# A change to a kernel

A Trainium2 kernel in raw Bass. Each change is traced through the code before it is run; then its result is given, and at the end why.

## The inputs

From the reference program:

~~~python
D_MODEL = 1024
BATCH = 1
SEQ = 512
DEPTH = 2
N_MIXERS = 2
QK_DIM = 64
V_DIM = 2 * QK_DIM
N_HEADS = D_MODEL // V_DIM
ROPE_DIM = QK_DIM // 4
ROPE_THETA = 500000.0
Q_BLOCK = 128
POOL_WINDOWS = (2, 4, 8, 16)
N_POOL_GROUPS = len(POOL_WINDOWS)
POOL_GROUP = D_MODEL // N_POOL_GROUPS
D_FF = 4 * D_MODEL
EPS = 1e-6
LAMBDA_STD = 0.1
kernel_name = "hybrid_diffattn_multiscale_pool_encoder"
_drawn_inputs = setup_inputs
def setup_inputs(seed: int = 0) -> dict:
    key = jax.random.key(seed)
    ks = jax.random.split(key, 20)
    n_attn = (DEPTH + N_MIXERS - 1) // N_MIXERS
    n_pool = DEPTH // N_MIXERS
    f32 = jnp.float32
    nrm = lambda k, shape, s: jax.random.normal(k, shape, f32) * s
    x = jax.random.normal(ks[0], (BATCH, SEQ, D_MODEL), f32)
    offsets = jax.random.randint(ks[1], (BATCH, 1), 0, 4096, dtype=jnp.int32)
    positions = (offsets + jnp.arange(SEQ, dtype=jnp.int32)[None, :]).astype(jnp.int32)
    return {
        "x": x,
        "positions": positions,
        "norm_mix": 1.0 + nrm(ks[2], (DEPTH, D_MODEL), 0.05),
        "norm_mlp": 1.0 + nrm(ks[3], (DEPTH, D_MODEL), 0.05),
        "attn_w_qkv": nrm(ks[4], (n_attn, D_MODEL, 3 * D_MODEL), D_MODEL ** -0.5),
        "attn_w_o": nrm(ks[5], (n_attn, N_HEADS * V_DIM, D_MODEL), (N_HEADS * V_DIM) ** -0.5),
        "attn_q_gain": 1.0 + nrm(ks[6], (n_attn, QK_DIM), 0.05),
        "attn_k_gain": 1.0 + nrm(ks[7], (n_attn, QK_DIM), 0.05),
        "attn_lam_q1": nrm(ks[8], (n_attn, QK_DIM), LAMBDA_STD),
        "attn_lam_k1": nrm(ks[9], (n_attn, QK_DIM), LAMBDA_STD),
        "attn_lam_q2": nrm(ks[10], (n_attn, QK_DIM), LAMBDA_STD),
        "attn_lam_k2": nrm(ks[11], (n_attn, QK_DIM), LAMBDA_STD),
        "attn_sub_gain": 1.0 + nrm(ks[12], (n_attn, V_DIM), 0.05),
        "pool_w": nrm(ks[13], (n_pool, N_POOL_GROUPS, POOL_GROUP, POOL_GROUP), POOL_GROUP ** -0.5),
        "pool_scale": 0.5 + nrm(ks[14], (n_pool, D_MODEL), 0.05),
        "mlp_w1": nrm(ks[15], (DEPTH, D_MODEL, D_FF), D_MODEL ** -0.5),
        "mlp_w2": nrm(ks[16], (DEPTH, D_FF, D_MODEL), D_FF ** -0.5),
    }
def setup_inputs(seed=0):
    import zlib
    import numpy as np
    out = dict(_drawn_inputs(seed))
    spreads = {}
    factors = {'attn_lam_k1': 8.0, 'attn_lam_q2': 8.0}
    for name, (base, spread) in spreads.items():
        noise = np.random.default_rng([zlib.crc32(name.encode()), seed]).standard_normal(out[name].shape)
        drawn = base * np.exp(spread * noise) if base else spread * noise
        out[name] = __import__('jax').numpy.asarray(drawn.astype(out[name].dtype))
    for name, factor in factors.items():
        out[name] = (out[name] * factor).astype(out[name].dtype)
    return out
~~~

## The kernel

This version passes the check below. Parts that the changes do not touch are left out, as marked.

~~~python
import math
from contextlib import ExitStack
import numpy as np
import concourse.bass as bass
from concourse import mybir
F32 = mybir.dt.float32
F32R = mybir.dt.float32r
I32 = mybir.dt.int32
ALU = mybir.AluOpType
ACT = mybir.ActivationFunctionType
AX = mybir.AxisListType
P = 128
D = 1024
# ... lines 14 to 16 left out
VD = 128
NH = D // VD
# ... lines 19 to 27 left out
BANK = 512
SLAB = 8 * BANK
PIECE = SLAB // 4
FB = 512
# ... lines 32 to 126 left out
def build_trunk(nc, x, positions, norm_mix, norm_mlp, w_qkv, w_o, q_gain, k_gain, lam_q1, lam_k1,
                lam_q2, lam_k2, sub_gain, pool_w, pool_scale, w1, w2, out):
    ctx = ExitStack()
    with ctx:
# ... lines 131 to 138 left out
        def sb(name, shape, dt=F32):
            t = at(name, shape, dt, cursor[0])
            cursor[0] += size(shape)
            return t
# ... lines 143 to 152 left out
        def sem(name):
            return ctx.enter_context(nc.semaphore(name))
        raw = [sb(f"raw{k}", [P, PIECE]) for k in range(4)]
# ... lines 156 to 164 left out
        qkT0 = [sb(f"qkT{part}0", [P, 2, S], F32R) for part in ("_hi", "_lo")]
# ... lines 166 to 199 left out
        u_part_lo = {A11: a11_lo[:], A12: u_lo[:, 2:4, early], A22: u_lo[:, 2:4, later]}
        u_part_lo |= {n: s_lo[:, k, :, :] for k, n in enumerate(S_ORDER)}
        aT_hi, aT_lo, p0, p1, oc, osq, qkT1_hi, qkT1_lo = inside(
            scratch, ("aT_hi", [P, 2, S], F32R), ("aT_lo", [P, 2, S], F32R),
            ("p0", [P, 2, S], F32), ("p1", [P, 2, S], F32),
            ("oc", [P, 2, S], F32), ("osq", [P, S], F32),
            ("qkT1_hi", [P, 2, S], F32R), ("qkT1_lo", [P, 2, S], F32R))
        qkT_hi, qkT_lo = [qkT0[0], qkT1_hi], [qkT0[1], qkT1_lo]
        probs = [p0, p1]
        x_sq, lam_in, lam_t, ropet, in_rows, pos_rows, posi = inside(
            scratch, ("x_sq", [P, NT, D], F32),
            ("lam_in", [P, 4, QK], F32), ("lam_t", [P, 2, QK], F32), ("ropet", [P, 16, NT * HALF], F32),
            ("in_rows", [P, P], F32), ("pos_rows", [P, P], F32), ("posi", [P, P], I32))
        qs0, qs1, qs2, qs3, qsq0, qsq1, rt0, rt1 = inside(
            x_region, *[(f"qs{k}", [P, S], F32) for k in range(4)], ("qsq0", [P, S], F32), ("qsq1", [P, S], F32),
            ("rt0", [P, 2 * NT, ROPE], F32), ("rt1", [P, 2 * NT, ROPE], F32))
        qs, qsq, rt = [qs0, qs1, qs2, qs3], [qsq0, qsq1], [rt0, rt1]
        (val1,) = inside(x_region, ("val1", [P, 2, NT, BANK], F32R))
        val = [val0, val1]
        ident = sb("ident", [P, P])
        ones = sb("ones", [P, P])
        rope_c = [sb(f"rope_c{n}", [P, NT, ROPE]) for n in "qk"]
        rope_s = [sb(f"rope_s{n}", [P, NT, ROPE]) for n in "qk"]
        minus_half = sb("minus_half", [P, 8])
        gcol = sb("gcol", [P, 4, NC])
        in_col = sb("in_col", [P, NC])
        qk_col = sb("qk_col", [P, 2])
        sub_col = sb("sub_col", [P, 1])
        neg_lam = sb("neg_lam", [P, 1])
        lam_e = sb("lam_e", [P, 4])
        in_ss = sb("in_ss", [P, NT])
        in_v = sb("in_v", [P, NT])
        in_r = sb("in_r", [P, NT])
        st_v = sb("st_v", [P, 8])
        st_r = sb("st_r", [P, 8])
        qk_ss = sb("qk_ss", [P, 2, 8])
        qk_v = sb("qk_v", [P, 2, 8])
        qk_r = sb("qk_r", [P, 2, 8])
        nmax = sb("nmax", [P, 2, 2])
        lsum = sb("lsum", [P, STEPS, 2])
        rl1 = sb("rl1", [P, 2])
        mixc = sb("mixc", [P, 2, 1])
        o_ss = sb("o_ss", [P, NT])
        o_sq = sb("o_sq", [P, NT])
        o_v = sb("o_v", [P, NT])
        o_r = sb("o_r", [P, NT])
        posf = sb("posf", [P, NT])
        inv_freq = sb("inv_freq", [P, HALF])
        rope_g = sb("rope_g", [P, 2, ROPE])
        assert cursor[0] <= nc.sbuf_usable_end, (cursor[0], nc.sbuf_usable_end)
        pair = [ctx.enter_context(nc.psum_tensor(f"pair{k}", [P, 2, BANK], F32)) for k in range(2)]
        bank = [pair[k // 2][:, k % 2, :] for k in range(4)]
        bank += [ctx.enter_context(nc.psum_tensor(f"bank{k}", [P, BANK], F32)) for k in range(4, 8)]
        x_loaded = [sem(f"x_loaded{k}") for k in range(NT)]
        in_rows_loaded = sem("in_rows_loaded")
        pos_rows_ready = sem("pos_rows_ready")
        in_col_turned = sem("in_col_turned")
        pos_turned = sem("pos_turned")
        in_col_known = sem("in_col_known")
        pos_known = sem("pos_known")
        pos_loaded = sem("pos_loaded")
        rope_loaded = sem("rope_loaded")
        lam_loaded = sem("lam_loaded")
        gains_loaded = sem("gains_loaded")
        raw_loaded = [sem(f"raw_loaded{k}") for k in range(4)]
        stored = [sem(f"stored{k}") for k in range(4)]
        w_hi_done = sem("w_hi_done")
        w_lo_done = sem("w_lo_done")
        consts = sem("consts")
        cols_filled = sem("cols_filled")
        cols_ready = sem("cols_ready")
        sq_done = sem("sq_done")
        v_done = sem("v_done")
        r_done = sem("r_done")
        y_kept = sem("y_kept")
        x_summed = sem("x_summed")
        x_added = sem("x_added")
        x_in_turned = sem("x_in_turned")
        h_hi_done = sem("h_hi_done")
        h_lo_done = sem("h_lo_done")
        proj_done = sem("proj_done")
        qk_copied = sem("qk_copied")
        qk_squared = sem("qk_squared")
        qk_v_done = sem("qk_v_done")
        qk_r_done = sem("qk_r_done")
        qk_ready = sem("qk_ready")
        v_hi_done = sem("v_hi_done")
        v_lo_done = sem("v_lo_done")
        rope_reduced = sem("rope_reduced")
        rope_act = sem("rope_act")
        rope_ready = sem("rope_ready")
        lam_act = sem("lam_act")
        lam_exp = sem("lam_exp")
        scored = sem("scored")
        max_done = sem("max_done")
        exp_done = sem("exp_done")
        mix_rooted = sem("mix_rooted")
        mix_known = sem("mix_known")
        a_done = sem("a_done")
        turned = sem("turned")
        turn_kept = sem("turn_kept")
        turn_lo_done = sem("turn_lo_done")
        side_turned = sem("side_turned")
        side_kept = sem("side_kept")
        side_lo_done = sem("side_lo_done")
        pv_done = sem("pv_done")
        o_kept = sem("o_kept")
        o_squared = sem("o_squared")
        o_v_done = sem("o_v_done")
        o_normed = sem("o_normed")
        wo_ready = sem("wo_ready")
        wo_added = sem("wo_added")
        y_ready = sem("y_ready")
        y_added = sem("y_added")
        w2_loaded = {n: sem(f"w2_loaded_{n}") for n in PIECES}
        t_done = sem("t_done")
        w2_hi_done = sem("w2_hi_done")
        w2_lo_done = sem("w2_lo_done")
        up_piece = sem("up_piece")
        u_done = sem("u_done")
        s_done = sem("s_done")
        u_hi_done = sem("u_hi_done")
        xt_turned = sem("xt_turned")
        xt_added = sem("xt_added")
        xo_turned = sem("xo_turned")
        xo_added = sem("xo_added")
        n_hi = sem("n_hi")
        n_lo = sem("n_lo")
        n_squared = sem("n_squared")
        n_summed = sem("n_summed")
        n_stat = sem("n_stat")
        pool_rest = sem("pool_rest")
        pool_total = sem("pool_total")
        n_v = sem("n_v")
        n_r = sem("n_r")
        n_diag = sem("n_diag")
        n_spread = sem("n_spread")
        n_rbc = sem("n_rbc")
        h1_ready = sem("h1_ready")
        z_done = sem("z_done")
# ... lines 340 to 368 left out
        def turn_dst(what, n):
            if what == "map":
                return aT_hi[:, n % 2, :], aT_lo[:, n % 2, :]
# ... lines 372 to 400 left out
        def _(sp):
# ... lines 402 to 456 left out
            for k in range(2):
                sp.wait_ge(y_added, y_at(2 * NB - 1) + NU + k)
                half = slice(k * BANK // 2, (k + 1) * BANK // 2)
                sp.dma_start(ov[:, t, nh * BANK + half.start:nh * BANK + half.stop], sum_part((t, nh))[:, half])\
# ... lines 461 to 464 left out
        def _(pool):
# ... lines 466 to 487 left out
            def round_to(dst, src, scale=1.0):
                link(g.tensor_scalar(dst, src, scale, MAGIC, ALU.mult, ALU.add))
                link(g.tensor_scalar(dst, dst, -MAGIC, None, ALU.add))
# ... lines 491 to 494 left out
            def axpy(dst, c, a, b, scaled=T[12]):
                link(g.tensor_scalar(scaled, a, c, None, ALU.mult))
                link(g.tensor_tensor(dst, scaled, b, ALU.add))
            def angle_digits():
                pool.wait_ge(pos_known, 1)
                link(g.tensor_tensor(ang.rearrange("p (t i) -> p t i", i=HALF),
                                     posf[:].unsqueeze(2).to_broadcast([P, NT, HALF]),
                                     inv_freq[:].unsqueeze(1).to_broadcast([P, NT, HALF]), ALU.mult))
# ... lines 503 to 506 left out
            def fraction(dst, count, unit):
                frac = unit / TWO_PI
                c_a, c_b = split12(frac - round(frac))
                link(g.tensor_scalar(dst, count, c_a, None, ALU.mult))
# ... lines 511 to 513 left out
            def angle_turns():
                link(g.tensor_tensor(turns_, turns_, T[11], ALU.add))
# ... lines 516 to 521 left out
            def angle_reduced():
# ... lines 523 to 526 left out
                for n, shift in enumerate((0.0, math.pi / 2)):
                    link(g.tensor_scalar(T[n], low, shift, None, ALU.add))
# ... lines 529 to 531 left out
            def rope_tables():
                pool.wait_ge(rope_act, 1)
                pool.wait_ge(rope_loaded, 16 * 2)
                for n in range(2):
                    for table, src in ((rope_s[n], T[2]), (rope_c[n], T[3])):
                        sv = src.rearrange("p (t i) -> p t i", i=HALF)
                        for hf in range(2):
                            gb = rope_g[:, n:n + 1, hf * HALF:(hf + 1) * HALF].to_broadcast([P, NT, HALF])
                            link(g.tensor_tensor(table[:, :, hf * HALF:(hf + 1) * HALF], sv, gb, ALU.mult))
# ... lines 541 to 547 left out
            def qk_square(n):
# ... lines 549 to 551 left out
                g.tensor_tensor(qsq[n % 2][:], qs[n % 4][:], qs[n % 4][:], ALU.mult).then_inc(qk_squared, 1)
            def qk_root(n):
# ... lines 554 to 557 left out
                if n >= 2 * NT:
                    link(root)
                    half, which, t = n // 8, n // 4 % 2, n % 4
                    r = qk_r[:, n % 2, :].rearrange("p (h m) -> p h m", m=2).unsqueeze(3).to_broadcast([P, 4, 2, QK])
                    dst = qkn[:, 4 * half:4 * half + 4, which, t, :].rearrange("p h (m d) -> p h m d", m=2)
                    root = g.tensor_tensor(dst, qs[n % 4][:].rearrange("p (h m d) -> p h m d", h=4, m=2), r, ALU.mult)
# ... lines 564 to 569 left out
            for i in range(LAST + 1):
                if i >= 7 and (i - 7) % NT == 0:
# ... lines 572 to 575 left out
                    g.tensor_tensor(osq[:], oc[:, h % 2, :], oc[:, h % 2, :], ALU.mult).then_inc(o_squared, 1)
                if i >= 8 and (i - 8) % NT == 0:
# ... lines 578 to 580 left out
                    o_tile = oc[:, h % 2, :].rearrange("p (t d) -> p t d", t=NT)
                    g.tensor_tensor(o_tile, o_tile, o_r[:].unsqueeze(2).to_broadcast([P, NT, VD]), ALU.mult)\
                        .then_inc(o_normed, 1)
                for c in range(NC):
                    if X_ADDED[c] == i:
                        pool.wait_ge(y_kept, c + 1)
                        pool.wait_ge(x_summed, c + 1)
                        g.tensor_tensor(y_part[:, c, :], y_part[:, c, :], x_kept[:, c, :], ALU.add).then_inc(x_added, 1)
                    if X_SUMMED[c] == i:
                        pool.wait_ge(proj_done, NT * WO0)
                        g.tensor_tensor(x_kept[:, c, :], f32(hT_hi[:, c, :]), f32(hT_lo[:, c, :]), ALU.add)\
# ... lines 592 to 598 left out
            def norm_sums(m):
                for c in range(SUMMED[m]):
# ... lines 601 to 608 left out
                    g.tensor_tensor(nsum[:], first_sum, nsq[:, c % 4, :], ALU.add).then_inc(n_summed, 1)
# ... lines 610 to 632 left out
            def band(gi):
# ... lines 634 to 651 left out
                for t in (0, 1, NT - 1):
                    b0, b1, cols = reach(t)
                    part_f, part_hi = band_f[:, band_tile(t), cols], band_hi[:, gi, band_tile(t), cols]
                    link(g.tensor_tensor(part_f, part_f, inv_cnt[:, b0:b1], ALU.mult))
                    link(g.tensor_copy(part_hi, part_f))
                    if t in (0, NT - 1):
                        link(g.tensor_tensor(band_lo[:, gi, t // (NT - 1), cols], part_f, f32(part_hi), ALU.subtract))
# ... lines 659 to 682 left out
        def _(act):
# ... lines 684 to 686 left out
            def split_hi(s, k, slot):
                act.wait_ge(raw_loaded[k], s * 16 + 16)
                wait_used(act, s - 2)
                if s >= WO0:
                    a.activation(w_hi[slot][:, k * PIECE:(k + 1) * PIECE], raw[k][:], ACT.Copy).then_inc(w_hi_done, 1)
                    return
                for c in range(2):
                    cols = slice(c * BANK, (c + 1) * BANK)
                    last = a.activation(w_hi[slot][:, k * PIECE + c * BANK:k * PIECE + (c + 1) * BANK], raw[k][:, cols],
                                        ACT.Copy, scale=in_col[:, 2 * k + c:2 * k + c + 1])
                last.then_inc(w_hi_done, 1)
            def w1_hi(b, k):
# ... lines 699 to 703 left out
                a.activation(w_hi[0][:, k * PIECE:(k + 1) * PIECE], raw[k][:], ACT.Copy).then_inc(w_hi_done, 1)
            def pool_w_hi(k):
                act.wait_ge(raw_loaded[k], POOLS * 16 + 16)
                act.wait_ge(y_ready, y_at(NB - 1))
                a.activation(pw_hi[:, k, :], raw[k][:, 0:2 * GW], ACT.Copy).then_inc(w_hi_done, 1)
            def w2_hi(b, n):
# ... lines 710 to 722 left out
                a.activation(b_hi[home][:], w2_raw[n][:], ACT.Copy).then_inc(w2_hi_done, 1)
            def h_hi(n):
                t, half = n // 2, n % 2
                act.wait_ge(x_in_turned, n + 1)
                a.activation(hT_hi[:, 4 * half:4 * half + 4, t * P:(t + 1) * P],
                             bank[4 + n % 4][:].rearrange("p (c t) -> p c t", c=4), ACT.Copy)\
# ... lines 729 to 746 left out
            def qk_copy(n, src, tile):
# ... lines 748 to 752 left out
                a.activation(qs[n % 4][:], src[:], ACT.Copy, scale=in_r[:, n % NT:n % NT + 1]).then_inc(qk_copied, 1)
            def v_hi_part(half, t, src, tile):
                act.wait_ge(proj_done, tile + 1)
                if half:
                    act.wait_ge(qk_ready, 4 * NT)
                a.activation(val[half][:, 0, t, :], src[:], ACT.Copy, scale=in_r[:, t:t + 1]).then_inc(v_hi_done, 1)
            def keep_turn(what, n):
                hi, _ = turn_dst(what, n)
                if what == "map":
# ... lines 762 to 764 left out
                    a.activation(hi, turn_bank(what, n)[:], ACT.Copy).then_inc(turn_kept, 1)
# ... lines 766 to 769 left out
                a.activation(hi, turn_bank(what, n)[:], ACT.Copy, scale=turn_scale(what)).then_inc(side_kept, 1)
# ... lines 771 to 775 left out
                                          (q_gain, k_gain)[n][ROPE:QK].rearrange("(p a) -> p a", a=1))\
                                .then_inc(gains_loaded, 16)
                        return
                    if n == 2:
                        act.dma_start(sub_col[:], sub_gain.rearrange("(p a) -> p a", a=1)).then_inc(gains_loaded, 16)
                    for k in (2 * n - 4, 2 * n - 3):
                        act.dma_start(gcol[:, k, :], (norm_mlp[0], norm_mix[1], norm_mlp[1], pool_scale)[k]
                                      .rearrange("(c p) -> p c", p=P)).then_inc(gains_loaded, 16)
            for s in range(AHEAD):
                for t in range(NT):
                    if s == 1 and t < 2:
                        split_hi(2, 2 * t, 0)
                        split_hi(2, 2 * t + 1, 0)
                    if s == 2:
                        split_hi(3, t, 1)
                    if s == 0 and t == 2:
                        act.wait_ge(rope_reduced, 1)
                        a.activation(ropet[:, 2:4, :], ropet[:, 0:2, :], ACT.Sin).then_inc(rope_act, 1)
                    if s == 1:
                        if t == 0:
                            act.wait_ge(cols_filled, 1)
                        late_columns(t)
                    tile = NT * s + t
                    if PROJ[s][0] < 2:
                        qk_copy(tile, bank[tile % 4], tile)
                    else:
                        v_hi_part(0, t, bank[tile % 4], tile)
                        if t == 1:
                            act.wait_ge(cols_ready, 1)
                            keep_turn("q", 0)
                        if t == 2:
                            keep_turn("k", 0)
                if s == 1:
                    act.wait_ge(lam_exp, 1)
                    a.activation(lam_e[:, 0:2], lam_e[:, 2:4], ACT.Exp).then_inc(lam_act, 1)
            def exps(i):
                if i >= 2:
                    act.wait_ge(turned, i - 1)
                for m in range(2):
                    act.wait_ge(max_done, 2 * i + m + 1)
                    a.activation(probs[i % 2][:, m, :], bank[m][:], ACT.Exp,
                                 bias=nmax[:, i % 2, m:m + 1],
                                 accum_out=lsum[:, i, m:m + 1]).then_inc(exp_done, 1)
            for i in range(LAST + 1):
                for f in range(F_Y, F_END):
                    if TAKE[f] == i:
                        c = f - F_Y
                        act.wait_ge(x_summed, c + 1)
                        act.wait_ge(wo_ready, c + 1)
                        a.activation(y_part[:, c, :], bank[6 + f % 2][:], ACT.Copy).then_inc(y_kept, 1)
                if 2 <= i < STEPS + 2:
                    keep_turn("map", i - 2)
                if i < STEPS:
                    exps(i)
                if i in EXTRA:
                    keep_turn(*EXTRA[i])
                for f in range(F_Y):
                    if TAKE[f] == i and f < F_V:
                        qk_copy(2 * NT + f, bank[6 + f % 2], NT * AHEAD + f)
                    elif TAKE[f] == i:
                        v_hi_part(1, f - F_V, bank[6 + f % 2], NT * AHEAD + f)
                for s, steps in SPLIT.items():
                    for k in range(4):
                        if steps[k] == i:
                            split_hi(s, k, s % 2)
            def norm_tile(m, c):
                norm_hi(m, c)
                norm_square(m, c)
            def norm_ready(m, c):
                done, count = ((wo_added, 0), (xt_added, 0), (pool_added, 0))[m]
                act.wait_ge(done, count + c + 1)
            def norm_hi(m, c):
                norm_ready(m, c)
                a.activation(hT_hi[:, c, :], xT[:, c, :], ACT.Copy, scale=gcol[:, m, c:c + 1]).then_inc(n_hi, 1)
            def norm_square(m, c):
                norm_ready(m, c)
                if c >= 4:
                    act.wait_ge(n_summed, ADDED[m] + max(1, c - 4))
                elif m:
                    act.wait_ge(n_stat, NT * m)
                a.activation(nsq[:, c % 4, :], xT[:, c, :], ACT.Square).then_inc(n_squared, 1)
            for c in range(NC):
                norm_tile(0, c)
            def spread_copy(m):
                act.wait_ge(n_spread, m + 1)
                a.activation(r_bc[:], bank[(6 + 4 * m) % 8][:], ACT.Copy).then_inc(n_rbc, 1)
# ... lines 862 to 864 left out
            def part_hi(b, n):
# ... lines 866 to 869 left out
                a.activation(u_part_hi[n], u_part[n], ACT.Copy).then_inc(u_hi_done, 1)
            def norm_diag(layer):
                act.wait_ge(n_r, 2 * layer + 1)
                for t in range(NT):
                    a.activation(diag[:, t * P:(t + 1) * P], ident[:], ACT.Copy, scale=st_r[:, t:t + 1]).then_inc(n_diag, 1)
# ... lines 875 to 918 left out
            def plain_up(b):
# ... lines 920 to 926 left out
                for f in range(CH):
                    square(b, f)
                    act.wait_ge(u_done, b * CH + f + 1)
                    a.activation(u_hi[:, f, :], u_raw[:, f, :], ACT.Copy).then_inc(u_hi_done, 1)
# ... lines 931 to 944 left out
            def pool_hi(gi):
# ... lines 946 to 948 left out
                for t in range(NT):
                    a.activation(zn_hi[:, gi % 2, t, :],
                                 bank[(2 * gi + t // 2 + 4) % 8][:, t % 2 * GW:(t % 2 + 1) * GW],
                                 ACT.Copy, scale=st_r[:, t:t + 1]).then_inc(zn_hi_done, 1)
# ... lines 953 to 968 left out
        def _(dve):
# ... lines 970 to 976 left out
            def h_lo(n):
                t, half = n // 2, n % 2
                dve.wait_ge(h_hi_done, n + 1)
                dst = slice(4 * half, 4 * half + 4), slice(t * P, (t + 1) * P)
                v.tensor_tensor(hT_lo[:, dst[0], dst[1]], bank[4 + n % 4][:].rearrange("p (c t) -> p c t", c=4),
                                f32(hT_hi[:, dst[0], dst[1]]), ALU.subtract).then_inc(h_lo_done, 1)
            def split_lo(s, k, slot):
                dve.wait_ge(w_hi_done, s * 4 + (k + 1))
                if s >= WO0:
                    cols = slice(k * PIECE, (k + 1) * PIECE)
                    v.tensor_tensor(w_lo[slot][:, cols], raw[k][:], f32(w_hi[slot][:, cols]), ALU.subtract)\
                        .then_inc(w_lo_done, 1)
                    return
                for c in range(2):
                    cols = slice(k * PIECE + c * BANK, k * PIECE + (c + 1) * BANK)
                    last = v.scalar_tensor_tensor(w_lo[slot][:, cols], raw[k][:, c * BANK:(c + 1) * BANK],
                                                  in_col[:, 2 * k + c:2 * k + c + 1], f32(w_hi[slot][:, cols]),
                                                  ALU.mult, ALU.subtract)
# ... lines 995 to 1013 left out
            def input_squares(t):
                dve.wait_ge(x_loaded[t], 16)
                v.tensor_tensor_reduce(out=x_sq[:, t, :], in0=x_nat[:, t, :], in1=x_nat[:, t, :], scale=1.0, scalar=0.0,
                                       op0=ALU.mult, op1=ALU.add, accum_out=in_ss[:, t:t + 1]).then_inc(sq_done, 1)
# ... lines 1018 to 1034 left out
            v.tensor_scalar(in_v[:], in_ss[:], 1.0 / D, EPS, ALU.mult, ALU.add).then_inc(v_done, 1)
            def finish_columns():
                dve.wait_ge(lam_act, 1)
                link(v.tensor_tensor(neg_lam[:], lam_e[:, 1:2], lam_e[:, 0:1], ALU.subtract))
                link(v.tensor_scalar(neg_lam[:], neg_lam[:], -LAMBDA_INIT, None, ALU.add))
                dve.wait_ge(gains_loaded, 16 * 9)
                link(v.tensor_scalar(sub_col[:], sub_col[:], 1.0 - LAMBDA_INIT, None, ALU.mult))
                v.tensor_scalar(qk_col[:, 0:1], qk_col[:, 0:1], 1.0 / math.sqrt(QK), None, ALU.mult)\
                    .then_inc(cols_ready, 1)
            def qk_sum(n):
# ... lines 1045 to 1047 left out
                link(v.tensor_reduce(qk_ss[:, n % 2, :], qsq[n % 2][:].rearrange("p (g d) -> p g d", d=QK), AX.X, ALU.add))
                v.tensor_scalar(qk_v[:, n % 2, :], qk_ss[:, n % 2, :], 1.0 / QK, EPS, ALU.mult, ALU.add)\
                    .then_inc(qk_v_done, 1)
            def qk_norm(n):
                half, which, t = n // 8, n // 4 % 2, n % 4
                dve.wait_ge(qk_r_done, n + 1)
                full, turn = [P, 4, 2, QK], [P, 4, 2, ROPE]
                r = qk_r[:, n % 2, :].rearrange("p (h m) -> p h m", m=2).unsqueeze(3).to_broadcast(full)
                cos_t = rope_c[which][:, t, :].unsqueeze(1).unsqueeze(1).to_broadcast(turn)
                sin_t = rope_s[which][:, t, :].unsqueeze(1).unsqueeze(1).to_broadcast(turn)
                dst = qkn[:, 4 * half:4 * half + 4, which, t, :].rearrange("p h (m d) -> p h m d", m=2)
                if n < 2 * NT:
                    link(v.tensor_tensor(dst, qs[n % 4][:].rearrange("p (h m d) -> p h m d", h=4, m=2), r, ALU.mult))
# ... lines 1061 to 1063 left out
                link(v.tensor_tensor(rc, dst[:, :, :, 0:ROPE], cos_t, ALU.mult))
                link(v.tensor_tensor(rs, dst[:, :, :, 0:ROPE], sin_t, ALU.mult))
                link(v.tensor_tensor(dst[:, :, :, 0:HALF], rc[:, :, :, 0:HALF], rs[:, :, :, HALF:ROPE], ALU.subtract))
                last = v.tensor_tensor(dst[:, :, :, HALF:ROPE], rc[:, :, :, HALF:ROPE], rs[:, :, :, 0:HALF], ALU.add)
                last.then_inc(qk_ready, 1)
            def v_lo_part(half, t, src):
                dve.wait_ge(v_hi_done, NT * half + t + 1)
                v.scalar_tensor_tensor(val[half][:, 1, t, :], src[:], in_r[:, t:t + 1], f32(val[half][:, 0, t, :]),
                                       ALU.mult, ALU.subtract)\
                    .then_inc(v_lo_done, 1)
            def turn_lo(what, n):
# ... lines 1075 to 1080 left out
                dve.wait_ge(side_kept, SIDE_NO[what, n] + 1)
                v.scalar_tensor_tensor(lo, src, turn_scale(what), f32(hi), ALU.mult, ALU.subtract)\
                    .then_inc(side_lo_done, 1)
            for t in range(NT):
                split_lo(1, t, 1)
            dve.wait_ge(lam_loaded, 16 * 4)
            lam_sum = [v.tensor_tensor_reduce(out=lam_t[:, n, :], in0=lam_in[:, 2 * n, :],
                                              in1=lam_in[:, 2 * n + 1, :], scale=1.0, scalar=0.0,
                                              op0=ALU.mult, op1=ALU.add,
                                              accum_out=lam_e[:, 2 + n:3 + n]) for n in range(2)]
            lam_sum[1].then_inc(lam_exp, 1)
            for s in range(AHEAD):
                for t in range(NT):
                    n = NT * s + t
                    if s == 1 and t < 2:
                        split_lo(2, 2 * t, 0)
                        split_lo(2, 2 * t + 1, 0)
                    if s == 2:
                        split_lo(3, t, 1)
                    if n < 2 * NT:
                        qk_sum(n)
                    if 1 <= n <= 2 * NT:
                        qk_norm(n - 1)
                    if n >= 2 * NT:
                        v_lo_part(0, t, bank[n % 4])
                    if n == 2 * NT:
                        turn_lo("q", 0)
                    if n == 2 * NT + 2:
                        turn_lo("k", 0)
                if s == 1:
                    finish_columns()
            def maxima(i):
                dve.wait_ge(scored, i + 1)
                if i >= 2:
                    dve.wait_ge(exp_done, 2 * (i - 1))
                for m in range(2):
                    v.tensor_reduce(nmax[:, i % 2, m:m + 1], bank[m][:], AX.X, ALU.max, negate=True).then_inc(max_done, 1)
            def o_keep(n):
                h, pair = divmod(n, 2)
                dve.wait_ge(pv_done, 2 * n + 2)
                if h >= 2 and pair == 0:
                    dve.wait_ge(side_turned, SIDE_NO["o", h - 2] + 1)
                v.tensor_reduce(oc[:, h % 2, 2 * pair * VD:(2 * pair + 2) * VD].rearrange("p (t d) -> p t d", t=2),
                                bank[5][:].rearrange("p (t m d) -> p t d m", t=2, m=2), AX.X, ALU.add)\
                    .then_inc(o_kept, 1)
            def mix_root(i):
                dve.wait_ge(exp_done, 2 * i + 2)
                v.reciprocal(rl1[:, i % 2:i % 2 + 1], lsum[:, i, 1:2]).then_inc(mix_rooted, 1)
            def mix_factor(i):
                dve.wait_ge(mix_rooted, i + 1)
                v.scalar_tensor_tensor(mixc[:, i % 2, :], lsum[:, i, 0:1], neg_lam[:, 0:1], rl1[:, i % 2:i % 2 + 1],
                                       ALU.mult, ALU.mult).then_inc(mix_known, 1)
            def combine(i):
                q = i % 2
                dve.wait_ge(mix_known, i + 1)
                v.scalar_tensor_tensor(probs[q][:, 0, :], probs[q][:, 1, :], mixc[:, q, :], probs[q][:, 0, :],
                                       ALU.mult, ALU.add).then_inc(a_done, 1)
            for i in range(LAST + 1):
                if i - 1 in EXTRA:
                    turn_lo(*EXTRA[i - 1])
                for f in range(F_V, F_Y):
                    if TAKE[f] + 1 == i:
                        v_lo_part(1, f - F_V, bank[6 + f % 2])
                if i >= 5 and i % 2 and (i - 5) // 2 < 2 * NH:
                    o_keep((i - 5) // 2)
                if 1 <= i <= STEPS:
                    mix_root(i - 1)
                if i < STEPS:
                    maxima(i)
                if 1 <= i <= STEPS:
                    mix_factor(i - 1)
                if 2 <= i < STEPS + 2:
                    turn_lo("map", i - 2)
                if 1 <= i <= STEPS:
                    combine(i - 1)
                if i >= 7 and (i - 7) % NT == 0:
                    h = (i - 7) // NT
                    mine = lsum[:, NT * h:NT * h + NT, 0]
                    v.scalar_tensor_tensor(o_sq[:], mine, EPS, mine, ALU.mult, ALU.mult)
                    dve.wait_ge(o_squared, h + 1)
                    link(v.tensor_reduce(o_ss[:], osq[:].rearrange("p (t d) -> p t d", t=NT), AX.X, ALU.add))
                    if h:
                        dve.wait_ge(o_normed, h)
                    v.scalar_tensor_tensor(o_v[:], o_ss[:], 1.0 / VD, o_sq[:], ALU.mult, ALU.add).then_inc(o_v_done, 1)
                for f in range(F_V):
                    if TAKE[f] + 1 == i:
                        qk_sum(2 * NT + f)
                    if TAKE[f] + 2 == i:
                        qk_norm(2 * NT + f)
                for s, steps in SPLIT.items():
                    for k in range(4):
                        if steps[k] + 1 == i:
                            split_lo(s, k, s % 2)
            def add_wo(c):
                dve.wait_ge(wo_ready, NC + c + 1)
                dve.wait_ge(x_added, c + 1)
                v.tensor_tensor(xT[:, c, :], y_part[:, c, :], bank[c][:], ALU.add).then_inc(wo_added, 1)
            def norm_lo(m, c):
                dve.wait_ge(n_hi, NC * m + c + 1)
                v.scalar_tensor_tensor(hT_lo[:, c, :], xT[:, c, :], gcol[:, m, c:c + 1], f32(hT_hi[:, c, :]),
                                       ALU.mult, ALU.subtract).then_inc(n_lo, 1)
# ... lines 1182 to 1187 left out
            def norm_v(m):
                dve.wait_ge(n_stat, NT * (m + 1))
                v.tensor_scalar(st_v[:, 0:NT], bank[(7 + 4 * ((m + 1) // 2)) % 8][:, 0:NT], 1.0 / D, EPS, ALU.mult, ALU.add)\
                    .then_inc(n_v, 1)
            def hidden(b, f):
                dve.wait_ge(h1_ready, b * CH + f + 1)
                v.scalar_tensor_tensor(u_raw[:, f, :], up_bank(b, f)[:], 0.0, r_bc[:], ALU.max, ALU.mult)\
                    .then_inc(z_done, 1)
            def part_sum(b, n):
# ... lines 1197 to 1200 left out
                elif n == S1:
                    dve.wait_ge(u_done, CH * b + CH)
                    one, two, op = "A21", A22, ALU.add
# ... lines 1204 to 1215 left out
            def gather(b, idx, tt):
# ... lines 1217 to 1222 left out
                else:
                    dve.wait_ge(y_added, y_at(b - 1) + done)
                    last = v.tensor_tensor(dst, dst, src, ALU.add)
# ... lines 1226 to 1283 left out
            def sums(b):
                def combine_sums(dst, one, two, op=ALU.add):
# ... lines 1286 to 1312 left out
            def finish_unit(b, n):
# ... lines 1314 to 1317 left out
                v.tensor_tensor(dst, dst, bank[(4 + n % 4 + 4 * (b // NB)) % 8][:], ALU.add).then_inc(y_added, 1)
            def add_turned(c):
                dve.wait_ge(xt_turned, c + 1)
                v.tensor_tensor(xT[:, c, :], xT[:, c, :], bank[c % 4][:], ALU.add).then_inc(xt_added, 1)
            def add_old(n):
                dve.wait_ge(xo_turned, n + 1)
                dst = sum_part(UNITS[n])
                v.tensor_tensor(dst, dst, bank[4 + n % 4][:], ALU.add).then_inc(xo_added, 1)
# ... lines 1326 to 1361 left out
            def rest_of_sum():
                for k, c in enumerate((6, 7)):
# ... lines 1364 to 1366 left out
                    v.tensor_tensor(nsq[:, 1, :], nsq[:, 1, :], nsq[:, c % 4, :], ALU.add).then_inc(pool_rest, 1)
                dve.wait_ge(n_summed, ADDED[2])
                dve.wait_ge(pool_rest, 2)
                v.tensor_tensor(nsum[:], nsum[:], nsq[:, 1, :], ALU.add).then_inc(pool_total, 1)
# ... lines 1371 to 1373 left out
            def pool_lo(gi):
                for t in range(NT):
# ... lines 1376 to 1378 left out
                    v.scalar_tensor_tensor(zn_lo[:, gi % 2, t, :],
                                           bank[(2 * gi + t // 2 + 4) % 8][:, t % 2 * GW:(t % 2 + 1) * GW],
                                           st_r[:, t:t + 1], f32(zn_hi[:, gi % 2, t, :]),
                                           ALU.mult, ALU.subtract).then_inc(zn_lo_done, 1)
            def pool_add(c):
                dve.wait_ge(pooled, c + 1)
                v.scalar_tensor_tensor(xT[:, c, :], bank[(c + 4) % 8][:], gcol[:, 3, c:c + 1], xT[:, c, :],
                                       ALU.mult, ALU.add).then_inc(pool_added, 1)
# ... lines 1387 to 1421 left out
            for k, half in enumerate((slice(0, BANK // 2), slice(BANK // 2, BANK))):
                dve.wait_ge(y_ready, y_at(b) + NU + k)
                dve.wait_ge(xo_added, NU)
                dst = sum_part(UNITS[NU - 1])[:, half]
                src = bank[(4 + (NU - 1 - 3 * k) % 4 + 4 * (b // NB)) % 8]
                v.tensor_tensor(dst, dst, src[:, half], ALU.add).then_inc(y_added, 1)
        @block.tensor
        def _(pe):
            def mm(o, lhsT, rhs, start=False, stop=False, **kw):
                return nc.tensor.matmul(o, lhsT, rhs, start=start, stop=stop, **kw)
            def three(o, lh, ll, rh, rl_, start, stop):
                mm(o, lh, rh, start=start)
                mm(o, lh, rl_)
                return mm(o, ll, rh, stop=stop)
            pe.wait_ge(consts, 3)
            def turn_in(t):
                pe.wait_ge(x_loaded[t], 16)
                for half in range(2):
                    n = 2 * t + half
                    if n >= 4:
                        pe.wait_ge(h_lo_done, max(H_AT[k] for k in range(n - 3)) + 1)
                    for c in range(4):
                        last = nc.tensor.transpose(bank[4 + n % 4][:, c * P:(c + 1) * P],
                                                   x_nat[:, t, (4 * half + c) * P:(4 * half + c + 1) * P], ident[:])
                    last.then_inc(x_in_turned, 1)
            def project(tile, dst, pieces=range(4)):
                s, t = divmod(tile, NT)
                hi, lo = w_hi[s % 2], w_lo[s % 2]
                for c in range(2 * pieces[0], 2 * pieces[-1] + 2):
# ... lines 1451 to 1454 left out
                    cols = slice(t * P, (t + 1) * P)
                    last = three(dst[:], hT_hi[:, c, cols], hT_lo[:, c, cols],
# ... lines 1457 to 1460 left out
            def turn(what, n):
# ... lines 1462 to 1464 left out
                elif what == "o":
                    pe.wait_ge(o_normed, n + 1)
                    src = [oc[:, n % 2, t * P:(t + 1) * P] for t in range(NT)]
# ... lines 1468 to 1495 left out
            for c in range(2):
                mm(bank[0][:], hT_hi[:, c, 0:P], w_hi[0][:, c * BANK:(c + 1) * BANK], start=c == 0)
                mm(bank[0][:], hT_lo[:, c, 0:P], w_hi[0][:, c * BANK:(c + 1) * BANK])
            pe.wait_ge(w_lo_done, 1)
            for c in range(2):
                mm(bank[0][:], hT_hi[:, c, 0:P], w_lo[0][:, c * BANK:(c + 1) * BANK])
            for t, pieces in ((1, (0,)), (0, (1,)), (1, (1,)), (2, (0, 1)), (0, (2,)), (1, (2,)), (2, (2,)),
                              (3, (0, 1, 2)), (0, (3,)), (1, (3,)), (2, (3,)), (3, (3,))):
                project(t, bank[t], pieces)
                if (t, pieces) in ((1, (0,)), (1, (1,))):
                    turn_in(2 + pieces[0])
            for tile in range(NT, NT * AHEAD):
                if tile >= 4:
                    pe.wait_ge(qk_copied, tile - 3)
                project(tile, bank[tile % 4])
                if tile == 2 * NT + 1:
                    turn("q", 0)
                if tile == 2 * NT + 2:
                    turn("k", 0)
            def scores(i):
                h, t = divmod(i, NT)
                hi, lo = qkT_hi[h % 2], qkT_lo[h % 2]
                if t == 0:
                    pe.wait_ge(side_lo_done, SIDE_NO["k", h] + 1)
                if i >= 1:
                    pe.wait_ge(exp_done, 2 * i)
                cols = slice(t * P, (t + 1) * P)
                for n, (lhs, rhs) in enumerate(((hi, hi), (hi, lo), (lo, hi))):
                    for m in range(2):
                        rows = slice(m * QK, (m + 1) * QK)
                        last = mm(bank[m][:], lhs[rows, 0, cols], rhs[rows, 1, :], start=n == 0, stop=n == 2)
                last.then_inc(scored, 1)
            def values(i):
                h, t = divmod(i, NT)
                half = h // (NH // 2)
                pe.wait_ge(turn_lo_done, i + 1)
                if t == 0:
                    pe.wait_ge(v_lo_done, NT * (half + 1))
                if t % 2 == 0 and i:
                    pe.wait_ge(o_kept, i // 2)
                cols = slice(h % 4 * VD, (h % 4 + 1) * VD)
                main = t % 2 * 2 * VD
                for k in range(NT):
                    keys = slice(k * P, (k + 1) * P)
                    mm(bank[5][:, main:main + 2 * VD], aT_hi[:, i % 2, keys], val[half][:, :, k, cols],
                       start=k == 0, skip_group_check=True)
                    last = mm(bank[5][:, main:main + VD], aT_lo[:, i % 2, keys], val[half][:, 0, k, cols],
                              stop=k == NT - 1, skip_group_check=True)
                last.then_inc(pv_done, 1)
            def filler(f, part):
                dst = bank[6 + f % 2]
                if part == 0:
                    g = f - 2
                    if 0 <= g < F_V:
                        pe.wait_ge(qk_copied, 2 * NT + g + 1)
                    elif F_V <= g < F_Y:
                        pe.wait_ge(v_lo_done, NT + g - F_V + 1)
                    elif g >= F_Y:
                        pe.wait_ge(y_kept, g - F_Y + 1)
                c = f - F_Y
                if f < F_Y:
                    project(NT * AHEAD + f, dst, (2 * part, 2 * part + 1))
                else:
                    for k in W_O_PARTS[c][part][1]:
                        pe.wait_ge(w_lo_done, 4 * WO0 + k + 1)
                        pe.wait_ge(side_lo_done, SIDE_NO["o", k] + 1)
                        last = w_o_part(dst, c, k, k == 0, k == W_O_DONE[c] - 1)
                    if k == W_O_DONE[c] - 1:
                        last.then_inc(wo_ready, 1)
            def w_o_part(dst, c, k, start, stop):
                slot = (WO0 + k // 4) % 2
                cols = slice(k % 4 * D + c * P, k % 4 * D + (c + 1) * P)
                return three(dst[:], w_hi[slot][:, cols], w_lo[slot][:, cols], oT[k][:, 0, :], oT[k][:, 1, :],
                             start, stop)
            def w_o_rest(cs, ks):
                for c in cs:
                    for k in ks:
                        if c == 0:
                            pe.wait_ge(w_lo_done, 4 * WO0 + k + 1)
                            pe.wait_ge(side_lo_done, SIDE_NO["o", k] + 1)
                        if k >= W_O_DONE[c]:
                            last = w_o_part(bank[c], c, k, k == W_O_DONE[c], k == NH - 1)
                    if ks[-1] == NH - 1:
                        last.then_inc(wo_ready, 1)
            for i in range(LAST):
                if i < 2:
                    pe.wait_ge(v_lo_done, 2 * i + 2)
                now = [part for part, step in FILL.items() if step == i]
                if i < STEPS:
                    scores(i)
                if i == STEPS + 1:
                    pe.wait_ge(exp_done, 2 * STEPS)
# ... lines 1588 to 1610 left out
            def up_part(b, f, c):
                cols = slice(c * FB + f * P, c * FB + (f + 1) * P)
                return three(up_bank(b, f)[:], w_hi[0][:, cols], w_lo[0][:, cols], hT_hi[:, c, :], hT_lo[:, c, :],
# ... lines 1614 to 1653 left out
            def products(b):
                for idx, (left, right) in enumerate(PRODUCTS):
                    hi, lo = u_part_hi[left], u_part_lo[left]
                    for tt in range(2):
# ... lines 1658 to 1664 left out
                        cols = slice(tt * P, (tt + 1) * P)
                        for k in range(2):
                            last = three(dst[:], hi[:, k, cols], lo[:, k, cols], b_hi[HI_HOME[right]][:, k, :],
                                         w2_lo[right][:, k, :], k == 0, k == 1)
                        last.then_inc(y_ready, 1)
            def unit(b, n, ks=range(CH)):
# ... lines 1671 to 1674 left out
                cols = slice(t * P, (t + 1) * P)
                for k in ks:
# ... lines 1677 to 1681 left out
                    last = three(dst[:], u_hi[:, k, cols], u_lo[:, k, cols], b_hi[PLAIN_HOME[piece_of]][:, k % 2, :],
# ... lines 1683 to 1685 left out
            def last_unit(b):
                n = NU - 1
                t, nh = UNITS[n]
                cols = slice(t * P, (t + 1) * P)
                for unit_of, half in ((n, slice(0, BANK // 2)), (n - 3, slice(BANK // 2, BANK))):
                    dst = bank[(4 + unit_of % 4 + 4 * (b // NB)) % 8]
                    pe.wait_ge(y_added, y_at(b) + (n - 3 if unit_of == n else unit_of + 1))
                    for k in range(CH):
                        piece_of = f"B{k // 2 + 1}{nh + 1}"
                        last = three(dst[:, half], u_hi[:, k, cols], u_lo[:, k, cols],
                                     b_hi[PLAIN_HOME[piece_of]][:, k % 2, half], w2_lo[piece_of][:, k % 2, half],
# ... lines 1697 to 1709 left out
            def stat(m, t):
# ... lines 1711 to 1716 left out
                dst, cols = bank[(7 + 4 * ((m + 1) // 2)) % 8][:, t:t + 1], slice(t * P, (t + 1) * P)
                last = mm(dst, nsum[:, cols], ones[:, 0:1], start=True, stop=m < 2)
                for c in range(SUMMED[2], NC) if m == 2 else ():
                    last = mm(dst, nsq[:, c % 4, cols], ones[:, 0:1], stop=c == NC - 1)
                last.then_inc(n_stat, 1)
            def spread(n):
                pe.wait_ge(n_diag, NT * (n + 1))
                mm(bank[(6 + 4 * n) % 8][:], ones[:], diag[:], start=True, stop=True).then_inc(n_spread, 1)
# ... lines 1725 to 1748 left out
            def pool_map(gi, ts=range(NT)):
                for t in ts:
                    for c in range(2):
# ... lines 1752 to 1755 left out
                        cols = slice(t * P, (t + 1) * P)
                        wc = slice(c * GW, (c + 1) * GW)
                        last = three(bank[(2 * gi + t // 2 + 4) % 8][:, t % 2 * GW:(t % 2 + 1) * GW],
                                     hT_hi[:, 2 * gi + c, cols], hT_lo[:, 2 * gi + c, cols],
# ... lines 1760 to 1762 left out
            def windows(c):
                gi = c // 2
                dst = bank[(c + 4) % 8]
                for t in range(NT):
                    b0, b1, cols = reach(t)
                    zc = slice(c % 2 * P, (c % 2 + 1) * P)
                    mm(dst[:, b0:b1], zn_hi[:, gi % 2, t, zc], band_hi[:, gi, band_tile(t), cols], start=t == 0,
                       skip_group_check=True)
                    if t in (0, NT - 1):
                        mm(dst[:, b0:b1], zn_hi[:, gi % 2, t, zc], band_lo[:, gi, t // (NT - 1), cols],
                           skip_group_check=True)
                    last = mm(dst[:, b0:b1], zn_lo[:, gi % 2, t, zc], band_hi[:, gi, band_tile(t), cols],
# ... lines 1775 to 1849 left out
~~~

## The check

Each version is built for the chip and then run in the instruction-level simulator with its race detector on. The run must end, and the outputs must be finite and agree with the reference within bounds. A version can fail by a data race, a semaphore race, a deadlock, NaN or inf, wrong values, a read of memory that it has not written, or a refusal by the build. The simulator fills memory that was never written with NaN and refuses most reads of bytes that still belong to an earlier tile.

## Change 1, to the kernel above

~~~diff
--- before.py
+++ after.py
@@ -1120,8 +1120,8 @@
                 dve.wait_ge(pv_done, 2 * n + 2)
                 if h >= 2 and pair == 0:
                     dve.wait_ge(side_turned, SIDE_NO["o", h - 2] + 1)
-                v.tensor_reduce(oc[:, h % 2, 2 * pair * VD:(2 * pair + 2) * VD].rearrange("p (t d) -> p t d", t=2),
-                                bank[5][:].rearrange("p (t m d) -> p t d m", t=2, m=2), AX.X, ALU.add)\
+                v.tensor_copy(oc[:, h % 2, 2 * pair * VD:(2 * pair + 2) * VD].rearrange("p (t d) -> p t d", t=2),
+                                bank[5][:].rearrange("p (t m d) -> p t m d", t=2, m=2)[:, :, 0, :])\
                     .then_inc(o_kept, 1)
             def mix_root(i):
                 dve.wait_ge(exp_done, 2 * i + 2)
@@ -1537,9 +1537,9 @@
                 main = t % 2 * 2 * VD
                 for k in range(NT):
                     keys = slice(k * P, (k + 1) * P)
-                    mm(bank[5][:, main:main + 2 * VD], aT_hi[:, i % 2, keys], val[half][:, :, k, cols],
+                    mm(bank[5][:, main:main + VD], aT_lo[:, i % 2, keys], val[half][:, 0, k, cols],
                        start=k == 0, skip_group_check=True)
-                    last = mm(bank[5][:, main:main + VD], aT_lo[:, i % 2, keys], val[half][:, 0, k, cols],
+                    last = mm(bank[5][:, main:main + VD].unsqueeze(1).to_broadcast([P, 2, VD]), aT_hi[:, i % 2, keys], val[half][:, :, k, cols],
                               stop=k == NT - 1, skip_group_check=True)
                 last.then_inc(pv_done, 1)
             def filler(f, part):
~~~

### Trace

1. Hunk one, `o_keep` on the Vector engine: `tensor_reduce` over `m` of all 512 columns of `bank[5]` becomes a `tensor_copy` of the `m = 0` columns into the same `oc` slice, still with `o_kept` +1. Hunk two, `values` on TensorE: the `aT_lo` product comes first and carries `start=k == 0`. The `aT_hi` product comes second, carries `stop`, and its output is `bank[5][:, main:main + VD]` broadcast to `[P, 2, VD]`. No semaphore, buffer or slot changes.

2. Shapes of the copy. `p (t m d) -> p t m d` with t=2, m=2 gives d=128, and `[:, :, 0, :]` is [P, 2, 128] at columns 0..127 and 256..383. The destination `oc[:, h % 2, 2*pair*VD:(2*pair+2)*VD]` is 256 columns seen as [P, 2, 128]. They agree. One fp32 PSUM input and an SBUF output are legal for VectorE.

3. Are the columns read all written? For t even `main = 0`, and for t odd `main = 256`. The `aT_lo` matmul writes 0..127 or 256..383, exactly the copied ranges. Columns 128..255 and 384..511 are no longer written, and no longer read. There is no NaN from that side.

4. Waits. `pe.wait_ge(turn_lo_done, i + 1)` precedes both products, so `aT_lo` may be read first; its producer subtracts the already kept `aT_hi`. `v_lo_done` at 4*(half+1) covers both planes of `val`. `last` is still the final matmul at k=3, and matmuls complete in order, so `pv_done` covers all eight. `o_keep(n)` waits for `pv_done` 2n+2: 2 for n=0, 4 for n=1, 32 for n=15. TensorE waits for `o_kept` i//2 at i=2 (1), i=16 (8) and i=30 (15) before reuse. `o_kept` still increments once per call. Bank 5 has no new race.

5. Written bits at the start. With i=0, k=0, `start=True` clears the bank's bits and writes columns 0..127, setting their bits. The second matmul then finds them set and accumulates. With i=1, k=0, the start clears bits again, including those of 0..127, but their data stays and that tile is complete. k=1..3 accumulate without start. Moving `start` to the narrower product is sound.

6. The broadcast output. `.unsqueeze(1).to_broadcast([P, 2, VD])` makes a step of 0 with count 2. The moving operand `val[half][:, :, k, cols]` is [P, 2, 128], so 256 results are produced: 128 for hi·V_hi (plane 0) and 128 for hi·V_lo (plane 1), both named to the same 128 PSUM columns. The size fits one bank and partitions come from dim 0. Shape rules give no refusal.

7. Do both results reach the sum? Needed for column d after k=0: lo·V_hi + hi·V_hi + hi·V_lo. The Trainium skill's PSUM page says that a matmul without the first flag adds the current output element where the bit is set. Taken strictly in sequence, that would add both. It does not say what happens when one instruction names an element twice. The Trainium skill's DMA page warns only of DMA that such repeats lose additions, which is another mechanism. If the old value is read for the whole pattern and then written back, column d gets old + hi·V_hi and is overwritten by old + hi·V_lo.

8. Size of the effect in that case. Over k=0..3 the column would hold only the sum of lo·V_hi and hi·V_lo. V_lo and `aT_lo` are residuals of rounding to fp32r, so the main product hi·V_hi disappears. `oc` then holds residuals, and `o_root` normalisation rescales noise. EPS enters scaled by `lsum` squared, so the values remain finite but unrelated to the attention output. Before the change each plane had its own 128 columns and the reduce added them, so nothing depended on repeated elements.

9. Other consumers. `osq` and `o_tile` read `oc` after `o_kept`-based ordering, whose counts are unchanged. `side_turned` still guards reuse of `oc` for h >= 2. VectorE neighbours gain no new read of fresh data. These close.

10. Weighing. Copy shape, coverage, waits and written bits all close. One access remains open: the matmul output with a zero step, which is right only if each repeated element is accumulated separately within one instruction. No line in the code closes it, and an evaluation over the whole output pattern keeps only the V_lo plane. The forecast is finite wrong values, with a pass the main alternative if accumulation is strictly per element in stream order, and a refusal of the zero-step output the smaller one.

Verdict before the run: it gives wrong values (chance of passing: 40 in 100).

### Result

The version was refused by the build.

~~~text
AssertionError: Matmult output 0 (bank5): the access pattern [[512, 128], [0, 2], [1, 128]] ([step, count] pairs, steps in elements) names some elements more than once. No semaphore wait can go between two writes of one instruction, and bass does not define which of them stays (an accumulating DMA loses additions). Name each element once, or split the instruction into several, each waiting for the one before to complete.
  line 1428, in build_trunk: @block.tensor
  line 1602, in _: values(i - 3)
  line 1542, in values: last = mm(bank[5][:, main:main + VD].unsqueeze(1).to_broadcast([P, 2, VD]), aT_hi[:, i % 2, keys], val[half][:, :, k, cols],
  line 1431, in mm: return nc.tensor.matmul(o, lhsT, rhs, start=start, stop=stop, **kw)
~~~

## Trying a fix

Step 10 left this zero-step output open and named its refusal. The message's `[0, 2]` is the broadcast of `bank[5]` in `values`, with 128 columns named twice. Each plane of `val` needs its own accumulating matmul onto those columns.

~~~diff
--- before.py
+++ after.py
@@ -1540,5 +1540,7 @@
                     mm(bank[5][:, main:main + VD], aT_lo[:, i % 2, keys], val[half][:, 0, k, cols],
                        start=k == 0, skip_group_check=True)
-                    last = mm(bank[5][:, main:main + VD].unsqueeze(1).to_broadcast([P, 2, VD]), aT_hi[:, i % 2, keys], val[half][:, :, k, cols],
+                    mm(bank[5][:, main:main + VD], aT_hi[:, i % 2, keys], val[half][:, 0, k, cols],
+                       skip_group_check=True)
+                    last = mm(bank[5][:, main:main + VD], aT_hi[:, i % 2, keys], val[half][:, 1, k, cols],
                               stop=k == NT - 1, skip_group_check=True)
                 last.then_inc(pv_done, 1)
~~~

Each output now names 128 distinct columns. The `aT_lo` product starts the sum at k=0, and the two `aT_hi` products add to the same written columns in queue order, as `three` does elsewhere. `last` remains the final matmul, so `pv_done` still covers all twelve. The copy reads only written columns. The remaining risk is a second refusal that this one hid, such as a shape or group check; it looks small. Chance of passing: 93 in 100.

The patched version passed the check.

The pass confirms that the narrower start, the sum of three products in 128 columns and the copy of `m = 0` agree with the reference within the check's bounds; the patched version was not run on a chip. The patch cures the fault and adds no wait. It gives up only the single `aT_hi` matmul over both planes, now two matmuls per `k`. The printed lines show no other broadcast output to mend.

## Why change 1 failed

The rule comes from the build's message: an output pattern of one instruction must name each element once, because no wait can go between two writes of one instruction. The order in which the results might accumulate is not reached. The Trainium skill's DMA page gives the same reason for a DMA's destination. Before the change the `aT_hi` output spanned `main:main + 2 * VD`, so each plane of `val` had its own columns, and the later `tensor_reduce` added the planes.

On a chip. The build refuses this version, so no program exists and nothing reaches a chip.

The trace in hindsight. Step 6 found the zero step with count 2 and then closed with "Shape rules give no refusal". It took fitting one bank and taking partitions from dim 0 as enough to make an output legal, without asking whether the builder accepts repeated output elements.

Step 7 set the DMA rule on repeated destination elements aside as "another mechanism". Its reason, that no wait fits between two writes of one DMA, applies equally to one instruction, so it should have raised the weight of a refusal. Steps 7 and 8 then followed arithmetic that no run reached; the loss of hi·V_hi was not observed. Step 10 ranked refusal as the smallest alternative although the trace had already isolated the access that caused it.

Step 8 also names `o_root`, which no printed line defines. The shapes of step 2, the coverage of step 3, the semaphore counts of step 4 and the moved `start` of step 5 hold, and the pass of the patched version agrees with them.

To carry over. When a change alters the output pattern of an instruction, compare the elements that the pattern names with the distinct ones: an output that names an element more than once, as a broadcast view with a step of 0 and a count above 1 does, is refused by the build, before any question of accumulation order arises.
